# A change to a kernel

A Trainium2 kernel in raw Bass. Each change is traced through the code before it is run; then its result is given, and at the end why.

## The inputs

From the reference program:

~~~python
D_MODEL = 1024
BATCH = 1
SEQ = 1024
DEPTH = 1
DEC_BATCH = 8
DEC_SEQ = 4
PAST_LEN = 8192
PAGE_SIZE = 128
N_BRANCH = 4
BRANCH_W = D_MODEL // 2
CONV_A_W = 3
A_GROUPS = 8
RET_HEADS = 4
RET_DK = BRANCH_W // RET_HEADS
RET_DV = BRANCH_W // RET_HEADS
ROPE_BASE = 10000.0
CONV_C_W = 31
C_GROUPS = 8
ML_HEADS = 4
ML_DK = BRANCH_W // ML_HEADS
CHUNK = 128
EPS = 1e-6
N_IN = 16 * BRANCH_W + 2 * ML_HEADS + N_BRANCH * D_MODEL
kernel_name = "hybrid_gated_parallel_conv_retnet_conformer_mlstm_step"
_drawn_inputs = setup_inputs
def setup_inputs(seed: int = 0) -> dict:
    key = jax.random.key(seed)
    ks = jax.random.split(key, 24)
    W = BRANCH_W
    f32 = jnp.float32
    def nrm(k, shape, s):
        return jax.random.normal(k, shape, f32) * s
    return {
        "x_prompt": nrm(ks[0], (BATCH, SEQ, D_MODEL), 1.0),
        "x_sample": nrm(ks[1], (DEC_BATCH, DEC_SEQ, D_MODEL), 1.0),
        "state_conv_a": nrm(ks[2], (DEPTH, DEC_BATCH, CONV_A_W - 1, W), 1.0),
        "state_ret": nrm(ks[3], (DEPTH, DEC_BATCH, RET_HEADS, RET_DK, RET_DV), 0.1),
        "state_conv_c": nrm(ks[4], (DEPTH, DEC_BATCH, CONV_C_W - 1, W), 1.0),
        "state_mlstm_C": nrm(ks[5], (DEPTH, DEC_BATCH, ML_HEADS, ML_DK, ML_DK), 0.1),
        "state_mlstm_n": nrm(ks[6], (DEPTH, DEC_BATCH, ML_HEADS, ML_DK), 0.1),
        "state_mlstm_m": nrm(ks[7], (DEPTH, DEC_BATCH, ML_HEADS), 1.0),
        "norm_g": 1.0 + nrm(ks[8], (DEPTH, D_MODEL), 0.05),
        "w_in": nrm(ks[9], (DEPTH, D_MODEL, N_IN), D_MODEL ** -0.5),
        "conv_a_w": nrm(ks[10], (DEPTH, CONV_A_W, W), CONV_A_W ** -0.5),
        "conv_c_w": nrm(ks[11], (DEPTH, CONV_C_W, W), CONV_C_W ** -0.5),
        "conv_c_b": nrm(ks[12], (DEPTH, W), 0.02),
        "ln_c_g": 1.0 + nrm(ks[13], (DEPTH, W), 0.05),
        "ln_c_b": nrm(ks[14], (DEPTH, W), 0.02),
        "ret_gn_g": 1.0 + nrm(ks[15], (DEPTH, W), 0.05),
        "ml_gn_g": 1.0 + nrm(ks[16], (DEPTH, W), 0.05),
        "ml_gate_b": jnp.concatenate([nrm(ks[17], (DEPTH, ML_HEADS), 0.1),
                                      jnp.linspace(3.0, 6.0, ML_HEADS, dtype=f32)[None, :]
                                      + nrm(ks[18], (DEPTH, ML_HEADS), 0.1)], axis=-1),
        "w_br": nrm(ks[19], (DEPTH, N_BRANCH, W, D_MODEL), W ** -0.5),
        "w_out": nrm(ks[20], (DEPTH, D_MODEL, D_MODEL), D_MODEL ** -0.5),
        "final_g": 1.0 + nrm(ks[21], (D_MODEL,), 0.05),
    }
def setup_inputs(seed=0):
    import zlib
    import numpy as np
    out = dict(_drawn_inputs(seed))
    spreads = {}
    factors = {'conv_c_b': 8.0, 'ln_c_g': 5.531, 'ln_c_b': 32.543, 'ret_gn_g': 4.073, 'ml_gn_g': 3.991}
    for name, (base, spread) in spreads.items():
        noise = np.random.default_rng([zlib.crc32(name.encode()), seed]).standard_normal(out[name].shape)
        drawn = base * np.exp(spread * noise) if base else spread * noise
        out[name] = __import__('jax').numpy.asarray(drawn.astype(out[name].dtype))
    for name, factor in factors.items():
        out[name] = (out[name] * factor).astype(out[name].dtype)
    return out
~~~

## The kernel

This version passes the check below. Parts that the changes do not touch are left out, as marked.

~~~python
from contextlib import ExitStack
import concourse.bass as bass
from concourse import mybir
F32 = mybir.dt.float32
F32R = mybir.dt.float32r
ALU = mybir.AluOpType
ACT = mybir.ActivationFunctionType
P = 128
D = 1024
KD = D // P
TP, NB, TS = 1024, 8, 4
NS = NB * TS
T = TP + NS
BLK = T // 3
SBK = T // 4
W = 512
HEADS = 4
CH = TP // P
# ... lines 19 to 21 left out
EXTW = TP + CW - 1 + NB * (TS + CW - 1)
CUEW = TP + AW - 1 + NB * (TS + AW - 1)
RING = 2
BANKS = 6
KP = 3
PARTS = (slice(0, 3), slice(3, 6), slice(6, 8))
# ... lines 28 to 34 stand in the diff
C_ID = 0
C_INT, C_WS, C_INTS, C_WSS, C_DEC, C_DECS, C_BM = 128, 132, 136, 140, 144, 148, 152
C1 = 160
C_TRI, C_MSK, C_TRIS, C_MSKS = 0, 128, 256, 288
C2 = 320
def make_plan():
    units, plan = [], []
    def phase(group, tasks):
        first, at = len(units), 0
        units.extend(group)
        blocks = [(u, b) for u in range(first, len(units)) for b in range(3)]
# ... lines 46 to 61 left out
    def attention(hd):
        t = [[("a", hd, 0)]]
        t += [[("b", hd, c - 1), ("a", hd, c)] for c in range(1, CH)]
        t += [[("b", hd, CH - 1), ("as", hd)], [("bs1", hd), ("pn", hd)], [("bs2", hd)],
              [("pr", hd)], [], [("pt", hd, 0)], [("pt", hd, 1)]]
        return t
# ... lines 68 to 72 left out
        return [("rq", cols(2048, h), h + 4), ("rk", cols(2560, h), h + 4), ("rv", cols(3072, h), h + 4)]
    def z(hd):
        return [("z", cols(7680, hd) if hd < 4 else cols(3584, hd - 4), hd)]
# ... lines 76 to 85 stand in the diff
            phase(mlstm(1), spread(attention(0), 1, 1.55))
        else:
            phase(late(mlstm(h), z(h - 1)), spread(attention(h - 1), 0, 2.05))
    for h in range(4):
        steps = attention(h + 3)
        tasks = spread(steps[:6], 0, 2)
        for x, step in zip((12, 13, 14, 15, 17, 18, 19, 22, 23), steps[6:]):
            tasks.setdefault(x, []).extend(step)
        if h:
            for i, x in enumerate((3, 7, 11, 13, 16, 19)):
                tasks.setdefault(x, []).append(("comb", h - 1, i))
            for c in range(3):
# ... lines 98 to 111 stand in the diff
    pairs = []
    rest = iter(gate_units[PLAIN_GATES:])
    def gate_pair():
        a, b = next(rest), next(rest)
        return ("g", (a, b), (("wg", a), ("wg", b)))
    def glu(g):
        return ("cvcg", g, (cols(4096, g), cols(4608, g)))
    def conv_a(g):
        return ("acau", g, (cols(512, g), cols(1024, g)))
    def out_a(g):
        return ("abaz", g, (cols(0, g), cols(1536, g)))
    def out_c(g):
        return ("cz", g, (cols(5120, g), cols(5120, g + 1)))
    late_tasks = {0: [("hist", 1), ("ahist",)], 1: [("t4", k) for k in range(4)]}
# ... lines 126 to 132 stand in the diff
        at = 14 * len(pairs)
        if kind[0] == "cvcg":
            tasks_at(at + 16, ("ext_out", kind[1]))
# ... lines 136 to 142 left out
        before = pairs[-1][0] if pairs else None
# ... lines 144 to 149 left out
    nw = len(pairs)
    first_pair = {("cvcg", g): w for w, (kind, g, _) in enumerate(pairs) if kind == "cvcg"}
    spots = [(w, s) for w, slots in enumerate(room) for s in slots]
    for g in range(4):
        for i in range(1, CW):
# ... lines 155 to 157 left out
            tasks_at(s, *([("tap0", g)] if i == 1 else []), ("tap", g, i))
            if i == 8:
                tasks_at(spots.pop(0)[1], ("tap_s", g))
# ... lines 161 to 174 stand in the diff
    spl, loads, users = [], [], {}
    order = iter([("win", w, i) for w in range(nw) for i in range(7)])
    queue = []
    ready = {0: None, 1: None, 2: None}
    def push_loads():
        while queue and queue[0][1] in ready:
            src, slot = queue.pop(0)
            plan_out.append(("load", len(loads), ready.pop(slot)))
            loads.append((src, slot))
            at_load[src] = len(loads) - 1
    def emit_split(item):
        plan_out.append(("split", len(spl)))
        at_split[item] = len(spl)
        spl.append(item)
        if item[0] == "win":
            if item[2] in (4, 5):
                ready[loads[at_load[("win", item[1], item[2] - 4)]][1]] = len(spl) - 1
        else:
            ready[loads[at_load[item]][1]] = len(spl) - 1
        push_loads()
    plan_out, at_load, at_split = [], {}, {}
    for n in range(n1):
        queue.append((("plain", n), n % 2))
    cyc = [n1 % 2, (n1 + 1) % 2, 2]
    for q in range(2 * nw):
# ... lines 200 to 207 stand in the diff
        if s[0] != "unit_end":
            plan_out.append(s)
            continue
# ... lines 211 to 226 stand in the diff
        slot_of[tile] = cycle[t % 6]
        prev[tile] = tiles[t - 6] if t >= 6 else None
    outs = [(n, j) for n in ORDER for j in range(KD)]
    final = {slot_of[t]: t for t in tiles[-6:]}
    pcyc = sorted(range(4), key=lambda s: tiles.index(final[s]))
# ... lines 232 to 235 left out
    for i, m in ((0, 12), (1, 13), (2, 14), (3, 21), (4, 22)):
        sequence.insert(sequence.index(("p", m)) + 1, ("keep", i))
# ... lines 238 to 251 left out
    at = 0
# ... lines 253 to 299 left out
def place(u, b):
    return 2 * b + u if u < 2 else 3 * u + b
# ... lines 302 to 369 left out
def gate_stores():
    use, pieces, by_sig = [0] * NT, {}, {}
    for (w, which, tp), idx in sorted(SIG.items(), key=lambda x: x[1]):
        kind, units, _ = PAIRS[w]
        if kind == "g":
            unit, blk = units[which // 20], 2 * tp + (which % 10 - 1)
# ... lines 376 to 396 left out
def hybrid_step(nc, xT, xtok, ngain, wa, wg, wi, wb, wo, vec, fg, gbias, c1, c2, decay, rot, ah, chist, m0, st,
                y, sa_p, sa_s, sc_p, sc_s, o_p, o_s, om_p, om_s):
    ctx = ExitStack()
    with ctx:
        base = -(-nc.sbuf_base // 32) * 32
        spot = [base]
        def at(name, shape, dt, offset):
            return nc.alloc_sbuf_tensor_at(name, shape, dt, offset=offset)
# ... lines 405 to 411 left out
        def sem(name):
            return ctx.enter_context(nc.semaphore(name))
        h_at = spot[0]
        h_hi = sb("h_hi", [P, KD, T], F32R)
        h_lo = sb("h_lo", [P, KD, T], F32R)
        acc_at = spot[0]
        acc = sb("acc", [P, KD, T])
# ... lines 419 to 437 left out
        eps = sb("eps", [P, 1])
        ng = sb("ng", [P, KD])
        ss = sb("ss", [P, 9, 2])
# ... lines 441 to 543 left out
        xr = [sb(f"xr{i}", [P, D]) for i in range(2)]
        yt = [sb(f"yt{i}", [P, D]) for i in range(2)]
        yo = [sb(f"yo{i}", [P, D]) for i in range(2)]
        fgb = sb("fgb", [P, D])
        squares = sb("squares", [P, D])
        assert spot[0] <= o_at + 8 * HEADS * T
        assert max(att_end, set_at + 32 * D) <= nc.sbuf_usable_end, (att_end, x_at)
        bank = [ctx.enter_context(nc.psum_tensor(f"bank{i}", [P, 512], F32)) for i in range(BANKS)]
        sums_ps = ctx.enter_context(nc.psum_tensor("sums_ps", [P, 1024], F32))
# ... lines 553 to 558 stand in the diff
        xt_in = [sem(f"xt_in{i}") for i in range(6)]
        const_in = sem("const_in")
        w_in = [sem(f"w_in{i}") for i in range(3)]
        wsum_done = sem("wsum_done")
# ... lines 563 to 585 left out
        freed = {"A": sem("freed_by_act"), "V": sem("freed_by_dve")}
# ... lines 587 to 591 left out
        total = sem("total")
# ... lines 593 to 596 left out
        sel_ready = sem("sel_ready")
# ... lines 598 to 607 left out
        gate_pe = sem("gate_pe")
        gate_dve = sem("gate_dve")
        gate_act = sem("gate_act")
# ... lines 611 to 646 left out
        xr_in = [sem(f"xr_in{i}") for i in range(2)]
        fin_hi = sem("fin_hi")
        fin_lo = sem("fin_lo")
        y_pe = sem("y_pe")
        y_sum = sem("y_sum")
        y_sq = sem("y_sq")
        y_act = sem("y_act")
        y_rec = sem("y_rec")
# ... lines 655 to 657 left out
        y_out = [sem(f"y_out{i}") for i in range(2)]
# ... lines 659 to 663 left out
        def seg(c):
            return slice(c * P, c * P + P) if c < CH else slice(TP, T)
# ... lines 666 to 708 left out
        def split_src(item):
# ... lines 710 to 716 left out
            first, second = stage_of(("win", w, 0)), stage_of(("win", w, 1))
# ... lines 718 to 723 left out
        def walk(handlers):
            for step in PLAN:
                if step[0] in handlers:
                    handlers[step[0]](*step[1:])
# ... lines 728 to 742 left out
            def wait(self):
                self.eng.wait_ge(self.s, self.n)
        @block.sync
        def _(sp):
            def load(q, after):
                item, slot = LOADS[q]
                ap = load_of(item)
                if after is not None:
                    sp.wait_ge(lo_done, after + 1)
                sp.dma_start(stage[slot][:, 0:ap.shape[-1]], ap).then_inc(w_in[slot], 16)
            for i in range(6):
                b, k0 = i // 2, 4 * (i % 2)
                sp.dma_start(xt[:, b, k0:k0 + 4, :], xT[b, :, k0:k0 + 4, :]).then_inc(xt_in[i], 16)
                if i == 1:
                    sp.dma_start(ng[:, :], ngain).then_inc(ng_in, 16)
                    sp.dma_start(cst[:, :], c1).then_inc(ident_in, 16)
                    load(0, None)
                    load(1, None)
# ... lines 761 to 770 stand in the diff
                    sp.wait_ge(freed["A"], FREED[("blk", u, b)][1])
                    sp.dma_start(g_rows[UNITS[u][2], :, tok(b)], gp[x % 2][:, :]).then_inc(gp_out[x % 2], 16)
            def prod(w, i, tp):
                if PAIRS[w][0] == "g" and signed("g", i):
                    idx = SIG[(w, SIG_AT[i], tp)]
                    unit, blk_, _ = GATE_OF[idx]
                    sp.wait_ge(sgt_ready, idx + 1)
                    sp.dma_start(g_rows[unit, :, sub(blk_)], sgt[idx % NT][:, :]).then_inc(g_out[idx % NT], 16)
            def oload(n, k):
                if n == 0 and k == 0:
                    sp.wait_ge(o_out, 16 * 16)
                    for s in ext_out:
                        sp.wait_ge(s, 64)
                    sp.wait_ge(misc_out, 64)
                if n and k == 0:
                    sp.wait_ge(blk_done, ALL_PRODUCTS)
                sp.dma_start(o_raw[n][:, k, :], o_rows[4 * ORDER[n] + k]).then_inc(o_in[k], 16)
            def gload(x):
# ... lines 789 to 791 left out
                if unit in PLAIN_GATE:
                    if b == 0:
                        for i in range(2):
                            sp.wait_ge(gp_out[i], 16 * (3 * PLAIN_GATES // 2))
                elif b == 0:
                    for slot, use in GATE_PIECES[unit]:
                        sp.wait_ge(g_out[slot], 16 * use)
                if x == 3:
                    sp.wait_ge(sgt_ready, len(SIG))
                if x == 48:
                    sp.wait_ge(blk_done, DONE[("pblk", 7, 2)])
                if piece_use(x) > 1:
                    sp.wait_ge(piece_used, x - (6 if x < 48 else 5) + 1)
                sp.dma_start(piece[piece_slot(x)][:, :], g_rows[unit, :, tok(b)]).then_inc(piece_in[piece_slot(x)], 16)
            walk({"load": load, "blk": blk, "prod": prod, "oload": oload, "gload": gload})
# ... lines 807 to 816 stand in the diff
                for _ in range(n):
                    pe.matmul(bank[4][:, 0:P], ones[:, :], ones[:, :], start=True, stop=True)
            def square_sums(b):
                pe.wait_ge(total, b + 1)
                for j in range(4):
                    mm = pe.matmul(tb[0:CK, 4 * b + j:4 * b + j + 1], sq[b % 2][:, 0, CK * j:CK * j + CK], ones[:, 0:1],
                                   start=True, stop=True)
                mm.then_inc(ss_done, 1)
            def spread_row(b):
                if b == 0:
                    pe.wait_ge(ident_in, 16)
                pe.wait_ge(recip_done, b + 1)
                for j in range(4):
                    mm = pe.matmul(rows[b][:, CK * j:CK * j + CK], rcol[:, 4 * b + j:4 * b + j + 1].to_broadcast([CK, P]),
# ... lines 831 to 842 stand in the diff
                    pe.wait_ge(*last[n_bank])
            def blk(u, b, half):
# ... lines 845 to 852 stand in the diff
                take(n % BANKS)
# ... lines 854 to 861 stand in the diff
                    if k in (0, 3, 6):
                        pe.wait_ge(hl_dve, 3 * b + k // 3 + 1)
                    pe.matmul(out, if_tile[:, k, :], h_hi[:, k, tok(b)], start=(k == 0), stop=False)
                    mm = pe.matmul(out, if_tile[:, k, :], h_lo[:, k, tok(b)], start=False, stop=(k == KD - 1))
                if half:
                    mm.then_inc(blk_done, 1)
            def blk_half(u, b, half):
# ... lines 869 to 872 left out
                for k in range(4 * half, 4 * half + 4):
                    hi = w_hi[u % RING][:, k * P:(k + 1) * P]
                    lo = w_lo[u % RING][:, k * P:(k + 1) * P]
# ... lines 876 to 878 left out
                    mm = pe.matmul(out, lo, h_hi[:, k, tok(b)], start=False, stop=(k == KD - 1))
                if half:
                    mm.then_inc(blk_done, 1)
            def prod(w, i, tp):
                kind, n = PAIRS[w][0], 2 * w + tp + 1
                tile = ("win", w, i)
# ... lines 885 to 917 left out
                first = i in (P1, P6, P5)
                for k in range(4):
                    hi, lo = hi_t[:, k * P:(k + 1) * P], lo_t[:, k * P:(k + 1) * P]
                    pe.matmul(out, hi, a_hi(k), start=(first and k == 0), stop=False, skip_group_check=True)
                    pe.matmul(out, hi, a_lo(k), start=False, stop=False, skip_group_check=True)
                    mm = pe.matmul(out, lo, a_hi(k), start=False, stop=(k == 3), skip_group_check=True)
                mm.then_inc(blk_done, 1)
            def pblk(m, b):
                n, nb = m // KD, (3 * m + b) % BANKS
                tile = ("p", m)
                if b == 0:
                    pe.wait_ge(lo_done, AT_SPLIT[tile] + 1)
                    if m % KD == 0:
                        pe.wait_ge(olo_done, 4 * n + 4)
                take(nb)
                e, c = FREED[("pblk", m, b)]
                last[nb] = (freed[e], c)
                out, hi_t, lo_t = bank[nb][:, 0:BLK], t_hi[SLOT_OF[tile]], t_lo[SLOT_OF[tile]]
                for k in range(4):
                    hi, lo = hi_t[:, k * P:(k + 1) * P], lo_t[:, k * P:(k + 1) * P]
                    pe.matmul(out, hi, o_hi[n][:, k, tok(b)], start=(k == 0), stop=False)
# ... lines 939 to 951 stand in the diff
                pe.matmul(tb[0:NS, 160:164], cst2[0:NS, C_TRIS:C_TRIS + NS], lf[0:NS, 32:36], start=True,
                          stop=True).then_inc(gate_pe, 1)
            def m4():
                pe.wait_ge(gate_dve, 4)
                pe.transpose(pb[0:32, 0:P], aa[:, 0:32], ident)
                pe.transpose(pb[0:32, P:2 * P], ff[:, 0:32], ident)
                pe.transpose(pb[0:4, 256:288], aa[0:NS, 32:36], ident[0:NS, 0:NS])
                pe.transpose(pb[0:4, 288:320], ff[0:NS, 32:36], ident[0:NS, 0:NS]).then_inc(gate_pe, 1)
            def m5():
                pe.wait_ge(gate_dve, 5)
                pe.matmul(tb[0:1, 0:32], cm[1][:, P - 1:P], ident[0:32, 0:32], start=True, stop=True)
                pe.matmul(tb[0:1, 32:64], ft[:, P - 1:P], ident[0:32, 0:32], start=True, stop=True).then_inc(gate_pe, 1)
            def m6():
# ... lines 965 to 968 left out
                for h in range(HEADS):
                    mm = pe.matmul(tb[:, 192 + 8 * h:200 + 8 * h], ident[0:4, h:h + 1].to_broadcast([4, P]), dms[:, :],
                                   start=True, stop=True)
                mm.then_inc(gate_pe, 1)
            def m7():
                pe.wait_ge(gate_dve, 7)
                pe.transpose(pb[:, 0:32], nm[:, :], ident[0:32, 0:32])
                for i in range(3):
                    mm = pe.transpose(pb[0:NS, 32 + 4 * i:36 + 4 * i], rs[:, i, :], ident[0:4, 0:4])
                mm.then_inc(gate_pe, 1)
            def mws():
                pe.wait_ge(gate_dve, 8)
                for h in range(HEADS):
                    mm = pe.matmul(pb[0:NS, h * NS:(h + 1) * NS], ident[0:4, h:h + 1].to_broadcast([4, NS]), rs[:, 0, :],
                                   start=True, stop=True)
                mm.then_inc(gate_pe, 1)
# ... lines 985 to 1034 left out
            def state_half(hd, half):
                e = width(hd)
                for i in range(4):
                    out = tb[:, 129 * i:129 * i + e] if i < 3 else pb[:, 258:258 + e]
                    mm = pe.matmul(out, kx[:, 4 * half + i, :], v1s[:, 0:e], start=True, stop=True)
                mm.then_inc(upd_ready, 1)
# ... lines 1041 to 1043 left out
            def pt(hd, half):
                pe.wait_ge(norm_done, hd + 1)
                if half == 0:
                    pe.wait_ge(upd_done, 2 * hd + 2)
                    for g, t in ((0, tb), (1, pb)):
                        for c in range(4):
                            mm = pe.transpose(t[:, c * P:(c + 1) * P], rt[:, 4 * g + c, 0:P], ident)
                        mm.then_inc(pt_ready, 1)
                else:
                    pe.wait_ge(pt_used, 3 * hd + 1)
                    pe.transpose(tb[:, 0:NS], rt[0:NS, CH, 0:P], ident[0:NS, 0:NS]).then_inc(pt_ready, 1)
            def lnm(b):
                pe.wait_ge(pt_used, 24)
                pe.wait_ge(ln_dve, 4 * b + 1)
                pe.matmul(tb[:, 0:BLK], ones[:, :], lnsq[:, 0, :], start=True, stop=True).then_inc(ln_pe, 1)
# ... lines 1059 to 1070 stand in the diff
                    take(2 * i + 1)
                if i >= 4:
                    pe.wait_ge(y_sum, 2 * (i - 3))
                for q in range(2):
                    out = ring[2 * (i % 4) + q][:, :]
                    for k in range(KD):
                        if i == 0 and q == 1 and k == 2:
                            pe.wait_ge(lo_done, NSPL)
                        t, cols = 4 * q + k // 2, slice(512 * (k % 2), 512 * (k % 2) + 512)
                        if t < 6:
# ... lines 1081 to 1089 stand in the diff
            own = Chain(act, act_step)
            def split(s):
                item = SPL[s]
                kind = item[0]
                if kind == "win":
                    w, i = item[1:]
                    if i in (P1, P2):
                        loaded(act, ("win", w, 0))
                    elif i == P4:
                        loaded(act, ("win", w, 1))
                    else:
                        act.wait_ge(wsum_done, 4 * w + {P5: 1, P6: 2, P7: 3, P3: 4}[i])
                else:
                    loaded(act, item)
                if kind == "plain" and item[1] >= RING:
                    act.wait_ge(blk_done, DONE[("blk", item[1] - RING, 2)])
                elif kind != "plain" and PREV[item] is None:
                    if SLOT_OF[item] >= 4:
                        act.wait_ge(upd_done, 16)
                    else:
                        act.wait_ge(blk_done, DONE[("blk", NU - 2 + (SLOT_OF[item] // 2 + NU) % 2, 2)])
                elif kind != "plain":
                    prev = PREV[item]
                    act.wait_ge(blk_done, DONE[("prod",) + prev[1:] + (1,)] if prev[0] == "win" else DONE[("pblk", prev[1], 2)])
                if item in (("keep", 3), ("keep", 4)):
                    act.wait_ge(piece_used, 48)
                if item == ("keep", 5):
                    act.wait_ge(acc_final, 1)
                act.activation(dst_of(item)[0], split_src(item), ACT.Copy).then_inc(hi_done, 1)
            def square(i):
# ... lines 1120 to 1123 left out
                act.activation(sq[b % 2][:, k0:k0 + 4, :], xt[:, b, k0:k0 + 4, :], ACT.Square).then_inc(sq_done, 1)
            def root(b):
                act.wait_ge(ss_done, b + 1)
                act.activation(rcol[:, 4 * b:4 * b + 4], tb[0:CK, 4 * b:4 * b + 4], ACT.Sqrt, scale=0.5,
                               bias=eps[0:CK, :]).then_inc(sqrt_done, 1)
            def upper(b, i):
                act.wait_ge(hn_dve, 3 * b + i + 1)
                ks = PARTS[i]
                act.activation(h_hi[:, ks, tok(b)], xt[:, b, ks, :], ACT.Copy).then_inc(hh_done, 1)
            act.wait_ge(ones_set, 4)
            own(act.activation(ss[:, 0, 1:2], eps[:, :], ACT.Sqrt))
# ... lines 1135 to 1144 stand in the diff
            square(4)
            root(1)
            square(5)
# ... lines 1148 to 1158 left out
            def blk(u, b):
                kind, _, info = UNITS[u]
                n = place(u, b)
                ps = bank[n % BANKS][:, 0:BLK]
# ... lines 1163 to 1165 left out
                if kind == "if":
# ... lines 1167 to 1170 left out
                    act.activation(gif[IFW - IFC:IFW, tok(b)], ps[IFW - IFC:IFW, :], ACT.Copy).then_inc(freed["A"], 1)
                elif kind in ("mq", "mo", "rv"):
                    hd = info
                    dst = {"mq": qkv[hd % 2][:, 0], "mo": ob[hd % 2][:, :], "rv": qkv[hd % 2][:, 2]}[kind]
                    act.activation(dst[:, tok(b)], ps, ACT.Copy).then_inc(freed["A"], 1)
                    if kind in ("mo", "rv") and b == 2:
                        act.wait_ge(freed["A"], FREED[("blk", u, b)][1])
                        act.sem_inc(qkv_act, 1)
                elif kind == "z":
                    if b == 0 and 3 <= info < 7:
                        act.wait_ge(qkv_dve, info + 2)
                    sigmoid_to_sg(u, b, ps)
                elif kind == "cv":
                    act.activation(cb[:, tok(b)], ps, ACT.Copy).then_inc(freed["A"], 1)
                elif kind == "cg":
                    sigmoid_to_sg(u, b, ps)
                    act.wait_ge(sg_ready, SGN[(u, b)] + 1)
                    act.sem_inc(freed["A"], 1)
                elif kind == "g":
                    m = GN[(u, b)]
# ... lines 1191 to 1199 stand in the diff
                own.wait()
                act.activation(ef[:, :], ef[:, :], ACT.Ln, bias=1.0).then_inc(gate_act, 1)
            def m7():
                act.wait_ge(gate_dve, 8)
                act.activation(ex[:, :, :], ex[:, :, :], ACT.Exp).then_inc(gate_act, 1)
                act.activation(decs[:, :, :], decs[:, :, :], ACT.Exp).then_inc(gate_act, 1)
            def mw(c):
                act.wait_ge(gate_dve, 9 + c)
                act.activation(wt[:, c, :, :], wt[:, c, :, :], ACT.Exp).then_inc(gate_act, 1)
            def mws():
                act.wait_ge(gate_dve, 17)
                act.activation(wts[:, :, :], wts[:, :, :], ACT.Exp).then_inc(gate_act, 1)
            def a(hd, c):
# ... lines 1213 to 1219 left out
                else:
                    act.wait_ge(gate_act, 13)
# ... lines 1222 to 1264 left out
            def prod(w, i, tp):
# ... lines 1266 to 1306 left out
            def osplit(n, k):
                act.wait_ge(o_in[k], 16 * (n + 1))
                act.activation(o_hi[n][:, k, :], o_raw[n][:, k, :], ACT.Copy).then_inc(ohi_done, 1)
            def tap0(g):
# ... lines 1311 to 1319 left out
                act.activation(conv_ps, ext[g % 2][:, 0:TP], ACT.Identity, scale=vc[:, g, V_CW:V_CW + 1],
                               bias=vc[:, g, V_CB:V_CB + 1]).then_inc(tap0_done, 1)
# ... lines 1322 to 1327 left out
            def lns(b):
                act.wait_ge(ln_pe, 2 * b + 2)
                act.activation(pb[:, 0:BLK], pb[:, 0:BLK], ACT.Sqrt, bias=eps[:, :]).then_inc(ln_act, 1)
            def ln3a(g):
                act.wait_ge(ln_dve, 12 + g)
                act.activation(sl[:, :], cc[g][:, :], ACT.Sigmoid, scale=vc[:, g, V_LG:V_LG + 1],
                               bias=vc[:, g, V_LB:V_LB + 1]).then_inc(ln_act, 1)
            def blk_end(u, b, half):
                if half:
                    blk(u, b)
            def fin_first(part):
                act.wait_ge(blk_done, DONE[("pblk", BRANCH_LAST[2], 2)])
# ... lines 1340 to 1366 stand in the diff
        def _(pool):
            def sums(w, pair):
                first, second = stage_of(("win", w, 0)), stage_of(("win", w, 1))
                if pair == 0:
                    if w == 0:
                        pool.wait_ge(upd_done, 16)
                    loaded(pool, ("win", w, 1))
                    pool.tensor_tensor(wsum[0][:, :], second[:, 0:W], second[:, W:D], ALU.add).then_inc(wsum_done, 1)
                    loaded(pool, ("win", w, 0))
                    pool.wait_ge(wsum_done, 4 * w + 1)
                    pool.tensor_tensor(wsum[1][:, :], wsum[0][:, :], first[:, 0:W], ALU.subtract).then_inc(wsum_done, 1)
                else:
                    pool.tensor_tensor(second[:, 0:W], first[:, 0:W], second[:, 0:W], ALU.subtract).then_inc(wsum_done, 1)
                    pool.wait_ge(wsum_done, 4 * w + 2)
                    pool.tensor_tensor(wsum[1][:, :], first[:, W:D], wsum[1][:, :], ALU.subtract).then_inc(wsum_done, 1)
            def split(s):
                item = SPL[s]
                if item[0] == "win" and item[2] == P1:
                    sums(item[1], 0)
                hi, lo = dst_of(item)
                pool.wait_ge(hi_done, s + 1)
                pool.tensor_tensor(lo, split_src(item), hi.bitcast(F32), ALU.subtract).then_inc(lo_done, 1)
                if item[0] == "win" and item[2] == P5:
                    sums(item[1], 1)
            pool.memset(ones[:, :], 1.0 / W).then_inc(ones_set, 1)
            pool.memset(eps[:, :], EPS).then_inc(ones_set, 1)
            pool.memset(if_tile.bitcast(F32), 0.0).then_inc(ones_set, 1)
            pool.memset(gif[:, :], 0.0).then_inc(ones_set, 1)
            def total_of(b):
                q, n = sq[b % 2], 4 * (b - 1)
                for i in range(2):
                    h = q[:, 4 * i:4 * i + 4, :]
                    pool.wait_ge(sq_done, 2 * b + i + 1)
                    pool.tensor_tensor(h[:, 0:2, :], h[:, 0:2, :], h[:, 2:4, :], ALU.add).then_inc(pool_step, 1)
                    pool.wait_ge(pool_step, n + 2 * i + 1)
# ... lines 1402 to 1410 stand in the diff
                pool.wait_ge(upd_done, 2 * hd + 2)
                pool.dma_start(o_s[hd], smp[:, :, :]).then_inc(smp_out, 16)
                pool.wait_ge(cn_final, 2 * hd + 2)
# ... lines 1414 to 1426 left out
            def comb_split(k, c):
                pool.wait_ge(comb_hi, 3 * k + c + 1)
                pool.tensor_tensor(c_lo[c][:, k, :, :], c_raw[c][:, k, :, :], c_hi[c][:, k, :, :].bitcast(F32),
                                   ALU.subtract).then_inc(comb_lo, 1)
            def t4(k):
                pool.wait_ge(t4_hi, k + 1)
                pool.tensor_tensor(h4(h_lo, k, 1), pairs2(t4f[k][:, :]), h4(h_hi, k, 1).bitcast(F32), ALU.subtract).then_inc(t4_lo, 1)
            def osplit(n, k):
                pool.wait_ge(ohi_done, 4 * n + k + 1)
                pool.tensor_tensor(o_lo[n][:, k, :], o_raw[n][:, k, :], o_hi[n][:, k, :].bitcast(F32),
                                   ALU.subtract).then_inc(olo_done, 1)
            def state_out(g):
# ... lines 1439 to 1441 left out
                pool.dma_start(sc_p[:, g], e[:, TP:TP + CW - 1]).then_inc(ext_out[g % 2], 16)
                pool.dma_start(sc_s[:, g], e[:, TP + CW - 1:].rearrange("p (n t) -> p n t", n=NB)[:, :, TS:]).then_inc(ext_out[g % 2], 16)
# ... lines 1444 to 1462 left out
            def blk(u, b, half):
# ... lines 1464 to 1473 left out
            def m7():
# ... lines 1475 to 1477 left out
            def m6():
# ... lines 1479 to 1491 left out
        def _(dve):
# ... lines 1493 to 1500 left out
            def reciprocal(b):
                dve.wait_ge(sqrt_done, b + 1)
                dve.reciprocal(rcol[:, 4 * b:4 * b + 4], rcol[:, 4 * b:4 * b + 4]).then_inc(recip_done, 1)
# ... lines 1504 to 1554 left out
            def blk(u, b, half):
# ... lines 1556 to 1559 left out
                ps = bank[n % BANKS][:, 0:BLK]
# ... lines 1561 to 1618 left out
            def prod(w, i, tp):
# ... lines 1620 to 1735 left out
            def gated_part(w, which, tp):
                kind, info, _ = PAIRS[w]
                ps = bank[{11: 0, 21: 2, 12: 4}[which] + tp][:, 0:SBK]
# ... lines 1739 to 1766 left out
            def comb4(k):
# ... lines 1768 to 1779 left out
            def pblk(m, b):
                x = 3 * m + b
                n, j = m // KD, OUTS[m][1]
                ps, gate = bank[x % BANKS][:, 0:BLK], piece[piece_slot(x)][:, :]
# ... lines 1784 to 1797 left out
            def m1():
                dve.wait_ge(gate_pe, 1)
                own(dve.tensor_copy(gg[:, 0:CH, :], tb[:, 0:64].rearrange("p (c g) -> p c g", g=8)))
                own(dve.tensor_copy(gg[0:NS, CH, :], tb[0:NS, 64:72]))
                own.wait()
                dve.sem_inc(gate_dve, 1)
# ... lines 1804 to 1807 left out
            def m2():
# ... lines 1809 to 1816 left out
            def m3():
# ... lines 1818 to 1824 left out
            def m4():
# ... lines 1826 to 1857 left out
            def m5():
# ... lines 1859 to 1868 left out
            def m6():
# ... lines 1870 to 1877 left out
            def m7():
# ... lines 1879 to 1893 left out
            def mw(c):
# ... lines 1895 to 1903 left out
            def mws():
# ... lines 1905 to 2089 left out
            def as_(hd):
                a(hd, CH)
            def fin_first(part):
# ... lines 2093 to 2108 stand in the diff
                    fin(i + 2)
                dve.wait_ge(xr_in[i % 2], 16 * (i // 2 + 1))
                if i >= 2:
# ... lines 2112 to 2125 stand in the diff
    log_g = np.log1p(-(2.0 ** (-5.0 - np.arange(HEADS))))
    t = np.arange(P)
    ts = np.arange(NS) % TS
# ... lines 2129 to 2214 left out
~~~

## The check

Each version is built for the chip and then run in the instruction-level simulator with its race detector on. The run must end, and the outputs must be finite and agree with the reference within bounds. A version can fail by a data race, a semaphore race, a deadlock, NaN or inf, wrong values, a read of memory that it has not written, or a refusal by the build. The simulator fills memory that was never written with NaN and refuses most reads of bytes that still belong to an earlier tile.

## Change 1, to the kernel above

~~~diff
--- before.py
+++ after.py
@@ -28,7 +28,7 @@
 CK = BLK // 4
 IFC, IFW = 8, 40
 ORDER = (1, 3, 0, 2)
-PLAIN_GATES = 4
+PLAIN_GATES = 2
 NT = 4
 V_CW, V_AW, V_CB, V_LG, V_LB, V_RG, V_MG = 0, 31, 34, 35, 36, 37, 38
 NV = 39
@@ -76,10 +76,11 @@
     def late(group, late_unit):
         return group[:2] + late_unit + group[2:]
     gate_units = [n * KD + j for n in ORDER for j in range(KD)]
-    gates = {10: [("m1",)], 11: [("m2",)], 14: [("m3",)], 15: [("m4",)], 19: [("m5",)], 22: [("m6",)], 24: [("m7",)]}
+    gates = {10: [("m0", 0)], 11: [("m0", 3)], 12: [("m0", 6), ("m1",)], 13: [("m2",)], 16: [("m3",)], 17: [("m4",)], 21: [("m5",)],
+             24: [("m6",)], 26: [("m7",)]}
     for c in range(0, CH, 2):
-        gates[28 + c // 2] = [("mw", c), ("mw", c + 1)]
-    gates[32] = [("mws",)]
+        gates[30 + c // 2] = [("mw", c), ("mw", c + 1)]
+    gates[34] = [("mws",)]
     phase([("if", ("wi", 0), 0)] + mlstm(0)[:2] + z(0) + mlstm(0)[2:], gates)
     for h in range(1, 4):
         if h == 1:
@@ -98,14 +99,14 @@
                 tasks.setdefault((20, 22, 23)[c], []).append(("comb_split", h - 1, c))
         phase(late(ret(h), z(h + 3)), tasks)
     tasks = {}
-    for x, step in zip((0, 1, 2, 4, 5, 6, 8, 9, 11, 13, 15, 17, 18, 20, 21), attention(7)):
+    for x, step in zip((0, 1, 2, 4, 5, 6, 8, 9, 11, 13, 15, 16, 17, 18, 19), attention(7)):
         tasks.setdefault(x, []).extend(step)
     for i in range(6):
         tasks.setdefault(2 * i + 1, []).append(("comb", 3, i))
     for c in range(3):
         tasks.setdefault(14 + 2 * c, []).append(("comb_split", 3, c))
     for k in range(4):
-        tasks.setdefault(24 + 3 * k, []).append(("comb4", k))
+        tasks.setdefault((20, 22, 24, 26)[k], []).append(("comb4", k))
     glu0 = [("cv", cols(4096, 0), 0), ("cg", cols(4608, 0), 0)]
     phase(late(glu0, z(7)) + [("g", ("wg", n), n) for n in gate_units[:PLAIN_GATES]], tasks)
     n1 = len(units)
@@ -126,7 +127,7 @@
     def tasks_at(at, *steps):
         late_tasks.setdefault(at, []).extend(steps)
     room = []
-    for what in (glu(1), None, conv_a(0), None, out_a(0), None, glu(2), None, conv_a(1), None, glu(3), None, out_a(1),
+    for what in (None, glu(1), None, conv_a(0), None, out_a(0), None, glu(2), None, conv_a(1), None, glu(3), None, out_a(1),
                  conv_a(2), None, out_a(2), None, conv_a(3), None, out_a(3), None, None, None, out_c(0), out_c(2),
                  None, None):
         kind = what or gate_pair()
@@ -161,14 +162,14 @@
                 spots.pop(0)
         if g < 2:
             tasks_at(s + 3, ("hist", g + 2))
-    at = s + 1
+    at = max(s + 1, 14 * pairs.index(conv_a(3)) + 26)
     for b in range(3):
         for late_by, step in ((0, "ln0"), (5, "lnm"), (6, "ln1"), (9, "ln1b"), (12, "lnv"), (13, "lns"), (15, "ln2")):
             tasks_at(at + 16 * b + late_by, (step, b))
     for g in range(4):
         tasks_at(at + 48 + 4 * g, ("ln3a", g))
         tasks_at(at + 50 + 4 * g, ("ln3", g))
-    assert at + 50 + 12 <= 14 * 23 + 8, at
+    assert at + 50 + 12 <= 14 * 24 + 8, at
     for k in range(4):
         tasks_at(14 * (nw - 2) + 3, ("oload", 0, k))
         tasks_at(14 * (nw - 2) + 9 + 3 * k, ("osplit", 0, k))
@@ -200,8 +201,8 @@
         queue.append((("win", q // 2, q % 2), cyc[q % 3]))
     first = plan
     push_loads()
+    emit_split(("plain", 0))
     emit_split(("plain", 1))
-    emit_split(("plain", 0))
     start_steps = plan_out
     plan_out = []
     for s in first:
@@ -211,16 +212,11 @@
         u = s[1]
         if u + RING < n1:
             emit_split(("plain", u + RING))
-        if u == n1 - 3:
-            emit_split(("win", 0, 0))
-        if u == n1 - 2:
-            emit_split(("win", 0, 1))
-            emit_split(("win", 0, 2))
-        if u == n1 - 1:
-            for i in range(3, 6):
+        if u >= n1 - 3:
+            for i in range(2 * (u - n1 + 3), 2 * (u - n1 + 4)):
                 emit_split(("win", 0, i))
     r1, r0 = (n1 - 1) % RING, (n1 - 2) % RING
-    cycle = [4, 2 * r0, 2 * r0 + 1, 2 * r1, 2 * r1 + 1, 5]
+    cycle = [4, 5, 2 * r0, 2 * r0 + 1, 2 * r1, 2 * r1 + 1]
     slot_of, prev = {}, {}
     tiles = [("win", w, i) for w in range(nw) for i in range(7)]
     for t, tile in enumerate(tiles):
@@ -553,6 +549,14 @@
         tb, pb = sums_ps[:, 0:512], sums_ps[:, 512:1024]
         conv_ps = sums_ps[:, 0:TP]
         ident = cst[:, C_ID:C_ID + P]
+        f_hi = at("f_hi", [P, KD, TP], F32R, h_at)
+        f_lo = at("f_lo", [P, KD, TP], F32R, h_at + 4 * KD * TP)
+        f_two = at("f_two", [P, KD, 2 * NS], F32R, h_at + 8 * KD * TP)
+        def final_hi(ks, c):
+            return f_two[:, ks, 0:NS] if c == CH else f_hi[:, ks, seg(c)]
+        def final_lo(ks, c):
+            return f_two[:, ks, NS:2 * NS] if c == CH else f_lo[:, ks, seg(c)]
+        by_turn = (CH,) + tuple(range(CH))
         g_rows = nc.dram_tensor("g_rows", [4 * KD, P, T], F32, kind="Internal").ap()
         o_rows = nc.dram_tensor("o_rows", [16, P, T], F32, kind="Internal").ap()
         nm_row = nc.dram_tensor("nm_row", [CH * HEADS, P], F32, kind="Internal").ap()
@@ -761,10 +765,10 @@
             sp.dma_start(vc[:, :, :], vec).then_inc(const_in, 16)
             sp.dma_start(m0t[:, :], m0).then_inc(const_in, 16)
             sp.dma_start(gb[:, :], gbias).then_inc(const_in, 16)
-            load(2, 1)
+            load(2, 0)
             sp.wait_ge(row_ready, 3)
             sp.dma_start(cst2[:, :], c2).then_inc(late_in, 16)
-            load(3, 0)
+            load(3, 1)
             def blk(u, b, half):
                 if half and UNITS[u][0] == "g":
                     x = GN[(u, b)]
@@ -807,10 +811,10 @@
             sp.wait_ge(blk_done, len(DONE))
             sp.dma_start(fgb[:, :], fg.partition_broadcast(P)).then_inc(late_in, 16)
             for i in range(9):
-                r0 = i * P if i < 8 else T - P
+                r0, n = by_turn[i] * P, (P if i else NS)
                 if i >= 2:
                     sp.wait_ge(y_sum, 2 * (i - 1))
-                sp.dma_start(xr[i % 2][:, :], xtok[r0:r0 + P, :]).then_inc(xr_in[i % 2], 16)
+                sp.dma_start(xr[i % 2][0:n, :], xtok[r0:r0 + n, :]).then_inc(xr_in[i % 2], 16)
         @block.tensor
         def _(pe):
             def keep_busy(n):
@@ -831,12 +835,11 @@
                                    ident[0:CK, 0:CK], start=True, stop=True)
                 mm.then_inc(row_ready, 1)
             pe.wait_ge(ones_set, 1)
-            keep_busy(20)
+            keep_busy(28)
             square_sums(0)
             keep_busy(3)
             spread_row(0)
-            keep_busy(14)
-            square_sums(1)
+            keep_busy(22)
             last = {}
             def take(n_bank):
                 if n_bank in last:
@@ -845,8 +848,8 @@
                 n = place(u, b)
                 if half:
                     blk_half(u, b, 1)
-                    if n == 1:
-                        square_sums(2)
+                    if u == 0 and b < 2:
+                        spread_row(b + 1)
                     return
                 if b == 0:
                     pe.wait_ge(lo_done, AT_SPLIT[("plain", u)] + 1)
@@ -854,8 +857,8 @@
                 e, c = FREED[("blk", u, b)]
                 last[n % BANKS] = (freed[e], c)
                 blk_half(u, b, 0)
-                if u == 0 and b < 2:
-                    spread_row(b + 1)
+                if n < 3 and u + b < 2:
+                    square_sums(n + 1)
             def if_half(b, half):
                 out = bank[place(0, b) % BANKS][0:IFW, 0:BLK]
                 for k in range(4 * half, 4 * half + 4):
@@ -939,13 +942,15 @@
                     pe.matmul(out, hi, o_lo[n][:, k, tok(b)], start=False, stop=False)
                     mm = pe.matmul(out, lo, o_hi[n][:, k, tok(b)], start=False, stop=(k == 3))
                 mm.then_inc(blk_done, 1)
-            def m1():
-                pe.wait_ge(gate_act, 1)
-                pe.wait_ge(sel_ready, 1)
-                for c in range(CH + 1):
+            def m0(first):
+                if first == 0:
+                    pe.wait_ge(gate_act, 1)
+                    pe.wait_ge(sel_ready, 1)
+                for c in range(first, first + 3):
                     r = P if c < CH else NS
                     mm = pe.matmul(tb[0:r, 8 * c:8 * c + 8], gif[:, seg(c)], sel[:, :], start=True, stop=True)
-                mm.then_inc(gate_pe, 1)
+                if c == CH:
+                    mm.then_inc(gate_pe, 1)
             def m3():
                 pe.wait_ge(gate_dve, 3)
                 pe.matmul(tb[:, 128:160], cst2[:, C_TRI:C_TRI + P], lf[:, 0:32], start=True, stop=True)
@@ -1059,12 +1064,12 @@
             def lnv(b):
                 pe.wait_ge(ln_dve, 4 * b + 3)
                 pe.matmul(pb[:, 0:BLK], ones[:, :], lnsq[:, 0, :], start=True, stop=True).then_inc(ln_pe, 1)
-            walk({"blk": blk, "prod": prod, "pblk": pblk, "m1": m1, "m3": m3, "m4": m4, "m5": m5, "m6": m6, "m7": m7, "mws": mws,
+            walk({"blk": blk, "prod": prod, "pblk": pblk, "m0": m0, "m3": m3, "m4": m4, "m5": m5, "m6": m6, "m7": m7, "mws": mws,
                   "a": a, "b": b, "as": as_, "bs1": bs1, "bs2": bs2, "pt": pt, "lnm": lnm, "lnv": lnv})
             ring = bank + [tb, pb]
             pe.wait_ge(lo_done, NSPL - 3)
             for i in range(9):
-                s = seg(i) if i < 8 else slice(T - P, T)
+                s = seg(by_turn[i])
                 pe.wait_ge(fin_lo, i + 3)
                 if i < 3:
                     take(2 * i)
@@ -1081,9 +1086,13 @@
                             hi, lo = wx_hi[t][:, cols], wx_lo[t][:, cols]
                         else:
                             hi, lo = w_hi[LAST_RING[t - 6]][:, cols], w_lo[LAST_RING[t - 6]][:, cols]
-                        pe.matmul(out, h_hi[:, k, s], hi, start=(k == 0), stop=False)
-                        pe.matmul(out, h_hi[:, k, s], lo, start=False, stop=False)
-                        mm = pe.matmul(out, h_lo[:, k, s], hi, start=False, stop=(k == KD - 1))
+                        if i == 0:
+                            pe.matmul(out[0:2 * NS, :], f_two[:, k, :], hi, start=(k == 0), stop=False)
+                            mm = pe.matmul(out[0:2 * NS, :], f_two[:, k, :], lo, start=False, stop=(k == KD - 1))
+                            continue
+                        pe.matmul(out, f_hi[:, k, s], hi, start=(k == 0), stop=False)
+                        pe.matmul(out, f_hi[:, k, s], lo, start=False, stop=False)
+                        mm = pe.matmul(out, f_lo[:, k, s], hi, start=False, stop=(k == KD - 1))
                     mm.then_inc(y_pe, 1)
         @block.scalar
         def _(act):
@@ -1135,10 +1144,10 @@
             square(0)
             square(1)
             split(0)
+            split(1)
             root(0)
             square(2)
             square(3)
-            split(1)
             upper(0, 0)
             upper(0, 1)
             upper(0, 2)
@@ -1191,9 +1200,10 @@
                     if m >= 2:
                         act.wait_ge(gp_out[m % 2], 16 * (m // 2))
                     act.activation(gp[m % 2][:, :], ps, ACT.Sigmoid).then_inc(freed["A"], 1)
-            def m1():
-                act.wait_ge(freed["A"], place(0, 2) + 1)
-                act.sem_inc(gate_act, 1)
+            def m0(first):
+                if first == 0:
+                    act.wait_ge(freed["A"], place(0, 2) + 1)
+                    act.sem_inc(gate_act, 1)
             def m2():
                 act.wait_ge(gate_dve, 2)
                 own(act.activation(ef[:, :], lf[:, :], ACT.Exp, scale=-1.0))
@@ -1340,27 +1350,27 @@
                 act.wait_ge(acc_done, 21 + part)
                 for i in range(2):
                     ks = slice(7 * part, 7 + part)
-                    act.activation(h_hi[:, ks, seg(i)], acc[:, ks, seg(i)], ACT.Copy).then_inc(fin_hi, 1)
+                    act.activation(final_hi(ks, by_turn[i]), acc[:, ks, seg(by_turn[i])], ACT.Copy).then_inc(fin_hi, 1)
             walk({"fin": fin_first, "blk": blk_end, "split": split, "prod": prod, "comb_split": comb_split, "t4": t4, "osplit": osplit,
-                  "m1": m1, "m2": m2, "m7": m7, "mw": mw,
+                  "m0": m0, "m2": m2, "m7": m7, "mw": mw,
                   "mws": mws, "a": a, "b": b, "as": as_, "bs1": bs1, "pr": pr, "tap0": tap0,
                   "ln1": ln1, "lns": lns, "ln3a": ln3a})
             act.wait_ge(acc_final, 1)
             def fin(i):
-                s = seg(i)
-                act.activation(h_hi[:, :, s], acc[:, :, s], ACT.Copy).then_inc(fin_hi, 1)
+                s = seg(by_turn[i])
+                act.activation(f_hi[:, :, s], acc[:, :, s], ACT.Copy).then_inc(fin_hi, 1)
             for i in range(9):
                 if i + 2 < 9:
                     fin(i + 2)
                 act.wait_ge(y_sum, 2 * i + 2)
                 if i:
                     act.wait_ge(y_sq, i)
-                act.activation(squares[:, :], yt[i % 2][:, :], ACT.Square, accum_out=ss[:, i, 0:1]).then_inc(y_sq, 1)
+                r0, n = by_turn[i] * P, (P if i else NS)
+                act.activation(squares[0:n, :], yt[i % 2][0:n, :], ACT.Square, accum_out=ss[0:n, i, 0:1]).then_inc(y_sq, 1)
                 act.wait_ge(y_sq, i + 1)
-                act.activation(ss[:, i, 1:2], ss[:, i, 0:1], ACT.Sqrt, scale=1.0 / D, bias=eps[:, :]).then_inc(y_act, 1)
-                r0, p0 = (i * P, 0) if i < 8 else (TP, P - NS)
+                act.activation(ss[0:n, i, 1:2], ss[0:n, i, 0:1], ACT.Sqrt, scale=1.0 / D, bias=eps[0:n, :]).then_inc(y_act, 1)
                 act.wait_ge(y_done, i + 1)
-                act.dma_start(y[r0:r0 + (P if i < 8 else NS), :], yo[i % 2][p0:P, :]).then_inc(y_out[i % 2], 16)
+                act.dma_start(y[r0:r0 + n, :], yo[i % 2][0:n, :]).then_inc(y_out[i % 2], 16)
             act.wait_ge(y_out[0], 16 * 5)
             act.wait_ge(y_out[1], 16 * 4)
         @block.gpsimd
@@ -1402,9 +1412,10 @@
                     pool.tensor_tensor(h[:, 0, :], h[:, 0, :], h[:, 1, :], ALU.add).then_inc(pool_step, 1)
                 pool.wait_ge(pool_step, n + 4)
                 pool.tensor_tensor(q[:, 0, :], q[:, 0, :], q[:, 4, :], ALU.add).then_inc(total, 1)
+            pool.wait_ge(total, 1)
             split(0)
+            split(1)
             total_of(1)
-            split(1)
             total_of(2)
             pool.dma_start(smp[:, :, :], st[0]).then_inc(smp_in, 16)
             def upd(hd):
@@ -2093,16 +2104,17 @@
                 for i in range(2):
                     ks = slice(7 * part, 7 + part)
                     dve.wait_ge(fin_hi, 2 * part + i + 1)
-                    TT(h_lo[:, ks, seg(i)], acc[:, ks, seg(i)], h_hi[:, ks, seg(i)].bitcast(F32), ALU.subtract).then_inc(fin_lo, 1)
+                    c = by_turn[i]
+                    TT(final_lo(ks, c), acc[:, ks, seg(c)], final_hi(ks, c).bitcast(F32), ALU.subtract).then_inc(fin_lo, 1)
             walk({"fin": fin_first, "blk": blk, "prod": prod, "pblk": pblk, "comb": comb, "comb4": comb4, "tap_a": tap_a, "tap_s": tap_s, "m1": m1, "m2": m2, "m3": m3, "m4": m4, "m5": m5, "m6": m6, "m7": m7, "mw": mw, "mws": mws,
                   "a": a, "b": b, "as": as_, "bs1": bs1, "bs2": bs2, "pn": pn, "pr": pr, "pt": pt, "tap": tap,
                   "ln0": ln0, "ln1": ln1, "ln1b": ln1b, "ln2": ln2, "ln3": ln3})
             own.wait()
             dve.sem_inc(acc_final, 1)
             def fin(i):
-                s = seg(i)
+                s = seg(by_turn[i])
                 dve.wait_ge(fin_hi, i + 3)
-                TT(h_lo[:, :, s], acc[:, :, s], h_hi[:, :, s].bitcast(F32), ALU.subtract).then_inc(fin_lo, 1)
+                TT(f_lo[:, :, s], acc[:, :, s], f_hi[:, :, s].bitcast(F32), ALU.subtract).then_inc(fin_lo, 1)
             dve.wait_ge(late_in, 32)
             for i in range(9):
                 if i + 2 < 9:
@@ -2112,14 +2124,21 @@
                     dve.wait_ge(y_sq, i - 1)
                 for q in range(2):
                     dve.wait_ge(y_pe, 2 * i + q + 1)
-                    s = slice(512 * q, 512 * q + 512)
-                    TT(yt[i % 2][:, s], (bank + [tb, pb])[2 * (i % 4) + q][:, :], xr[i % 2][:, s], ALU.add).then_inc(y_sum, 1)
+                    s, ps = slice(512 * q, 512 * q + 512), (bank + [tb, pb])[2 * (i % 4) + q]
+                    if i == 0:
+                        own(dve.tensor_copy(yo[0][0:NS, s], ps[NS:2 * NS, :]))
+                        own(TT(xr[0][0:NS, s], ps[0:NS, :], xr[0][0:NS, s], ALU.add))
+                        own.wait()
+                        TT(yt[0][0:NS, s], yo[0][0:NS, s], xr[0][0:NS, s], ALU.add).then_inc(y_sum, 1)
+                        continue
+                    TT(yt[i % 2][:, s], ps[:, :], xr[i % 2][:, s], ALU.add).then_inc(y_sum, 1)
+                n = P if i else NS
                 dve.wait_ge(y_act, i + 1)
-                dve.reciprocal(ss[:, i, 1:2], ss[:, i, 1:2]).then_inc(y_rec, 1)
+                dve.reciprocal(ss[0:n, i, 1:2], ss[0:n, i, 1:2]).then_inc(y_rec, 1)
                 dve.wait_ge(y_rec, i + 1)
                 if i >= 2:
                     dve.wait_ge(y_out[i % 2], 16 * (i // 2))
-                dve.scalar_tensor_tensor(yo[i % 2][:, :], yt[i % 2][:, :], ss[:, i, 1:2], fgb[:, :], ALU.mult,
+                dve.scalar_tensor_tensor(yo[i % 2][0:n, :], yt[i % 2][0:n, :], ss[0:n, i, 1:2], fgb[0:n, :], ALU.mult,
                                          ALU.mult).then_inc(y_done, 1)
 def _constants(np):
     f = np.float32
~~~

### Trace

1. Hunks in order.
- PLAIN_GATES goes from 4 to 2.
- m1 is cut into `m0` pieces, and the gate tasks move two slots later.
- attention(7) and comb4 move earlier.
- `room` gains one gate pair; the layer norm start and its assert move.
- `emit_split` order, window-0 splits and `cycle` change (slots 4 and 5 first).
- `f_hi`, `f_lo`, `f_two` are laid over h_hi/h_lo, and `by_turn` puts the sample rows first.
- SP load dependencies are swapped; the final xtok loads become n rows.
- PE start-up: `keep_busy` counts change, and `square_sums` and `spread_row` move inside `blk`.
- PE final products: i = 0 uses f_two as a 64-column operand.
- ACT split order, m0, fin and the final stores change.
- Pool gains `wait_ge(total, 1)` and splits 0 and 1 ahead of total_of(1).
- DVE fin and the final sum for i = 0 change.

2. Plan, splits and loads. n1 falls by 2, so its parity and r0, r1 hold. Splits are now plain 0, then plain 1, so load 2 (slot 0) waits on split 0 and load 3 (slot 1) on split 1. `load(2, 0)` and `load(3, 1)` match. Window tiles 0 and 1 take slots 4 and 5 and wait `upd_done` 16. attention(7) puts bs1 at x = 13 and bs2 at 15, ahead of the end of the third unit, about x = 18 if a unit takes six slots. Tiles 2 and 3 take ring r0 after unit n1-2: `NU - 2 + (r0 + NU) % 2` gives NU-2, which has ended. These agree. What slot 5 lies over is left out.

3. New buffers. h_hi and h_lo are 4·8·1056 = 33,792 bytes each, 67,584 together. f_hi takes 32,768, f_lo takes 32,768, and f_two 4·8·64 = 2,048: 67,584 exactly. Could a late reader of h lose data? `act.wait_ge(blk_done, DONE[("pblk", BRANCH_LAST[2], 2)])` comes after every prod, so PE's reads of h are finished.

4. PE start-up, walked. Before the walk, `square_sums(0)` waits total ≥ 1 and `spread_row(0)` waits recip_done ≥ 1. `square_sums(1)` is removed there and `square_sums(2)` is removed from n == 1. Their replacement after half 0 is
`if n < 3 and u + b < 2: square_sums(n + 1)`
with `place` giving `2 * b + u` for u < 2.
- (u, b) = (0, 0): n = 0, sum 0, so square_sums(1), waiting total ≥ 2.
- (1, 0): n = 1, sum 1, so square_sums(2), waiting total ≥ 3.
- (0, 1): n = 2, 2 < 3, sum 0 + 1 = 1 < 2, so square_sums(3), waiting total ≥ 4.
- (1, 1): n = 3, skipped.
The condition holds for three blocks, although only b = 1 and 2 remain to be summed.

5. Can total reach 4? There are three token blocks: SP sends six xt pieces, `b, k0 = i // 2, 4 * (i % 2)`, and ACT squares 0 to 5. Pool calls total_of(1) and total_of(2), each ending in one `.then_inc(total, 1)`. Block 0's increment is not in a printed line, but `square_sums(0)` and the new Pool line both wait total ≥ 1 for it. If it were 2, the wait `b + 1` for b = 1 would be met before total_of(1) finished. The consistent maximum is 3. No printed total_of(3) exists, and no seventh or eighth square feeds one.

6. Could (0, 1) with half 0 be skipped? `phase` builds blocks for every unit with b in range(3), and `blk` returns early only for half 1. Unit 0 is the "if" unit, and `blk_half` for it needs block 1 of h, so it must run. PE therefore stands at `wait_ge(total, 4)` in block (0, 1). Everything behind it on PE's instruction stream is held: the second half of (0, 1), spread_row(2), and all later products. DVE and SP then wait on row_ready (`sp.wait_ge(row_ready, 3)` needs three rows, but only rows 0 and 1 come). The wait never ends.

7. Is there an earlier cycle? spread_row(1), in (0, 0) half 1, needs recip_done 2. That follows from square_sums(1), root(1) and the reciprocal. root(1) comes after square(4) on ACT, and the sq reuse wait for it is left out. Pool now does splits 0 and 1 before total_of(1). ACT issues both hi splits before root(0), while Pool needs only hi_done 1 and 2, and its total ≥ 1 depends on squares 0 and 1, which come earlier on ACT. No cycle shows in the printed lines.

8. The m0 split. Three matmuls per call, first = 0, 3, 6; the one gate_pe increment comes at c = 8, and m1 on DVE still waits gate_pe 1. ACT's gate_act increment stays with first = 0. Counts hold.

9. Final i = 0. f_two as stationary operand gives 64 output rows: hi parts in 0–31, lo parts in 32–63. DVE copies rows 32–63 to yo, adds rows 0–31 to xr, waits its chain, then adds. Each TT has at most one PSUM input, and its SBUF inputs start at partition 0. xr[0] is reloaded only after y_sum 2. Legal and ordered.

10. fin_first. With `acc_done, 21 + part`, part 1 waits 22. That count suits 24 pblks of the last branch: 21 completes j = 0 to 6, and 22 adds (7, 0). Old segments 0 and 1 lie in columns 0–255 of block 0. Now i = 0 reads columns 1024–1055 of k = 7, in block 2 (704–1055), which would need 24. The increments are left out, so this is a likely read of values not yet final, not a proven one, and it sits at the end of the run.

11. Ranking. The PE wait for total ≥ 4 is met in the third block and holds on every schedule. The acc read of step 10 is never reached. The forecast is a hang: `square_sums(3)` waits for a fourth block total that nothing produces.

Verdict before the run: it deadlocks (chance of passing: 4 in 100).

### Result

The version deadlocked.

~~~text
DeadlockException: Deadlock detected!
simulate(): machine quiescent with 47 timeline(s) still parked — deadlock:
  core 0 I-12497: parked on SemWait { wait: SyncWait { sync_type: semaphore, id: 159, ant_name: Some("hn_dve"), wait_mode: sem_ge_imm, wait_value: Some(7), wait_reg: None }, receive_overhead_ns: 8 }
  core 0 I-1252: parked on SemWait { wait: SyncWait { sync_type: semaphore, id: 158, ant_name: Some("total"), wait_mode: sem_ge_imm, wait_value: Some(4), wait_reg: None }, receive_overhead_ns: 29 }
[cut]
~~~

## Trying a fix

Steps 4 to 6 found it: `total` ≥ 4 is PE's `square_sums(3)`; `hn_dve` ≥ 7 is ACT's `upper(2, 0)`, lacking row 2. The guard must admit only n = 0 and 1. Step 10's likely early read is mended by running part 1 of `fin_first` after `acc_final`.

~~~diff
--- before.py
+++ after.py
@@ -858,5 +858,5 @@
                 last[n % BANKS] = (freed[e], c)
                 blk_half(u, b, 0)
-                if n < 3 and u + b < 2:
+                if n < 2:
                     square_sums(n + 1)
             def if_half(b, half):
@@ -1352,9 +1352,10 @@
                     ks = slice(7 * part, 7 + part)
                     act.activation(final_hi(ks, by_turn[i]), acc[:, ks, seg(by_turn[i])], ACT.Copy).then_inc(fin_hi, 1)
-            walk({"fin": fin_first, "blk": blk_end, "split": split, "prod": prod, "comb_split": comb_split, "t4": t4, "osplit": osplit,
+            walk({"fin": lambda part: part or fin_first(0), "blk": blk_end, "split": split, "prod": prod, "comb_split": comb_split, "t4": t4, "osplit": osplit,
                   "m0": m0, "m2": m2, "m7": m7, "mw": mw,
                   "mws": mws, "a": a, "b": b, "as": as_, "bs1": bs1, "pr": pr, "tap0": tap0,
                   "ln1": ln1, "lns": lns, "ln3a": ln3a})
             act.wait_ge(acc_final, 1)
+            fin_first(1)
             def fin(i):
                 s = seg(by_turn[i])
@@ -2107,9 +2108,10 @@
                     c = by_turn[i]
                     TT(final_lo(ks, c), acc[:, ks, seg(c)], final_hi(ks, c).bitcast(F32), ALU.subtract).then_inc(fin_lo, 1)
-            walk({"fin": fin_first, "blk": blk, "prod": prod, "pblk": pblk, "comb": comb, "comb4": comb4, "tap_a": tap_a, "tap_s": tap_s, "m1": m1, "m2": m2, "m3": m3, "m4": m4, "m5": m5, "m6": m6, "m7": m7, "mw": mw, "mws": mws,
+            walk({"fin": lambda part: part or fin_first(0), "blk": blk, "prod": prod, "pblk": pblk, "comb": comb, "comb4": comb4, "tap_a": tap_a, "tap_s": tap_s, "m1": m1, "m2": m2, "m3": m3, "m4": m4, "m5": m5, "m6": m6, "m7": m7, "mw": mw, "mws": mws,
                   "a": a, "b": b, "as": as_, "bs1": bs1, "bs2": bs2, "pn": pn, "pr": pr, "pt": pt, "tap": tap,
                   "ln0": ln0, "ln1": ln1, "ln1b": ln1b, "ln2": ln2, "ln3": ln3})
             own.wait()
             dve.sem_inc(acc_final, 1)
+            fin_first(1)
             def fin(i):
                 s = seg(by_turn[i])
~~~

Blocks (0, 0) and (1, 0) now request the second and third totals, the only two still due, so row 2 can follow. Part 1 keeps its order and counts: `fin_hi` and `fin_lo` still reach 4 before the loop adds more, and `acc_final` covers the sample columns. DVE raises it before it waits for ACT, so no cycle arises. The moved plan tasks and the overlaid buffers could still hide another fault, since left-out lines govern them. Chance of passing: 72 in 100.

The patched version passed the check.

The pass confirms that PE gets past the three block totals (the patched version was not run on a chip). The patch cures the hang. The hunks for step 10's early read rest on left-out `acc_done` increments, and no run tested them alone. They give up the early start of part 1, also for segment 0. "DVE raises it before it waits for ACT" holds for part 1 only: `fin_first(0)` waits for `fin_hi` inside the walk.

## Why change 1 failed

The rule comes from the code: a wait must not exceed the increments made. Before the change `square_sums(1)` stood once ahead of the walk and `square_sums(2)` once at `n == 1`, so no guard could ask for a further total. A chip would hang too: the Trainium skill's page on debugging hangs names unsatisfiable semaphore waits as a usual cause.

The trace in hindsight. The forecast was right. Steps 4 to 6 decided it, and the message and the pass bear them out.

Step 10 named a second fault, a likely early read of `acc` for the sample columns of k = 7. The first run stopped before it, and the try changed those lines together with the guard, so no run shows whether it was real. Before the change both segments that `fin_first` read, columns 0 to 255, lay inside block 0, where a wait for 22 suits if `acc_done` counts the last branch's products one by one; the lines that raise it are left out. In the patched version part 1 waits for `acc_final`, which covers the sample columns.

Step 2 estimated unit slots; steps 2, 5, 7 and 10 met left-out lines.

To carry over. When a call that waits on a count is moved into a loop under a new guard, list every iteration that the guard admits and compare the largest wait value with the number of increments made.
